# A change to a kernel

A Trainium2 kernel in raw Bass. Each change is traced through the code before it is run; then its result is given, and at the end why.

## The inputs

From the reference program:

~~~python
D_MODEL = 1024
BATCH = 1
SEQ = 2048
DEPTH = 1
DEC_BATCH = 8
DEC_SEQ = 8
PAST_LEN = 16384
PAGE_SIZE = 128
N_MEM = 256
MIX_WIDTH = 2 * D_MODEL
ML_WIDTH = D_MODEL
ML_HEADS = 4
ML_HEAD_DIM = ML_WIDTH // ML_HEADS
CONV_CH = D_MODEL // 2
CONV_K = 3
XA_WIDTH = D_MODEL // 2
XA_HEADS = 4
XA_HEAD_DIM = XA_WIDTH // XA_HEADS
CHUNK = 64
EPS = 1e-6
IN_SIZES = [ML_WIDTH] * 5 + [ML_HEADS, ML_HEADS] + [CONV_CH] * 4 + [XA_WIDTH] * 2
IN_COLS = sum(IN_SIZES)
kernel_name = "hybrid_mlstm_shortconv_memxattn_step"
_drawn_inputs = setup_inputs
def setup_inputs(seed: int = 0) -> dict:
    key = jax.random.key(seed)
    ks = jax.random.split(key, 20)
    nrm = jax.random.normal
    f32 = jnp.float32
    x_prompt = nrm(ks[0], (BATCH, SEQ, D_MODEL), f32)
    x_sample = nrm(ks[1], (DEC_BATCH, DEC_SEQ, D_MODEL), f32)
    state_mlstm_C = 0.05 * nrm(ks[2], (DEPTH, DEC_BATCH, ML_HEADS, ML_HEAD_DIM, ML_HEAD_DIM), f32)
    state_mlstm_n = 0.5 * nrm(ks[3], (DEPTH, DEC_BATCH, ML_HEADS, ML_HEAD_DIM), f32)
    state_mlstm_m = jax.random.uniform(ks[4], (DEPTH, DEC_BATCH, ML_HEADS), f32, 0.0, 4.0)
    state_conv = 0.5 * nrm(ks[5], (DEPTH, DEC_BATCH, CONV_K - 1, CONV_CH), f32)
    cache_mem_k = nrm(ks[6], (DEPTH, DEC_BATCH, N_MEM, XA_HEADS, XA_HEAD_DIM), f32)
    cache_mem_v = nrm(ks[7], (DEPTH, DEC_BATCH, N_MEM, XA_HEADS, XA_HEAD_DIM), f32)
    mem_prompt = nrm(ks[8], (BATCH, N_MEM, D_MODEL), f32)
    g_norm = 1.0 + 0.05 * nrm(ks[9], (DEPTH, D_MODEL), f32)
    w_in = nrm(ks[10], (DEPTH, D_MODEL, IN_COLS), f32) * D_MODEL ** -0.5
    forget_bias = jnp.tile(jnp.linspace(3.0, 6.0, ML_HEADS, dtype=f32), (DEPTH, 1))
    b_if = jnp.concatenate([0.1 * nrm(ks[11], (DEPTH, ML_HEADS), f32),
                            forget_bias + 0.1 * nrm(ks[12], (DEPTH, ML_HEADS), f32)], axis=-1)
    g_head = 1.0 + 0.05 * nrm(ks[13], (DEPTH, ML_WIDTH), f32)
    conv_w = nrm(ks[14], (DEPTH, CONV_K, CONV_CH), f32) * CONV_K ** -0.5
    conv_b = 0.02 * nrm(ks[15], (DEPTH, CONV_CH), f32)
    g_mem = 1.0 + 0.05 * nrm(ks[16], (DEPTH, D_MODEL), f32)
    w_mem_kv = nrm(ks[17], (DEPTH, D_MODEL, 2 * XA_WIDTH), f32) * D_MODEL ** -0.5
    w_out = nrm(ks[18], (DEPTH, MIX_WIDTH, D_MODEL), f32) * MIX_WIDTH ** -0.5
    g_final = 1.0 + 0.05 * nrm(ks[19], (D_MODEL,), f32)
    return {"x_prompt": x_prompt, "x_sample": x_sample,
            "state_mlstm_C": state_mlstm_C, "state_mlstm_n": state_mlstm_n,
            "state_mlstm_m": state_mlstm_m, "state_conv": state_conv,
            "cache_mem_k": cache_mem_k, "cache_mem_v": cache_mem_v,
            "mem_prompt": mem_prompt,
            "g_norm": g_norm, "w_in": w_in, "b_if": b_if, "g_head": g_head,
            "conv_w": conv_w, "conv_b": conv_b, "g_mem": g_mem, "w_mem_kv": w_mem_kv,
            "w_out": w_out, "g_final": g_final}
def setup_inputs(seed=0):
    import zlib
    import numpy as np
    out = dict(_drawn_inputs(seed))
    spreads = {}
    factors = {'g_head': 2.912, 'conv_b': 8.0, 'cache_mem_k': 3.737, 'cache_mem_v': 2.917}
    for name, (base, spread) in spreads.items():
        noise = np.random.default_rng([zlib.crc32(name.encode()), seed]).standard_normal(out[name].shape)
        drawn = base * np.exp(spread * noise) if base else spread * noise
        out[name] = __import__('jax').numpy.asarray(drawn.astype(out[name].dtype))
    for name, factor in factors.items():
        out[name] = (out[name] * factor).astype(out[name].dtype)
    return out
~~~

## The kernel

This version passes the check below. Parts that the changes do not touch are left out, as marked.

~~~python
from contextlib import ExitStack
import concourse.bass as bass
from concourse import mybir
F32 = mybir.dt.float32
F32R = mybir.dt.float32r
ALU = mybir.AluOpType
ACT = mybir.ActivationFunctionType
AX = mybir.AxisListType
P = 128
D = 1024
KD = D // P
T = 2048
DB, DT = 8, 8
TS = DB * DT
TT = T + TS
NT = T // P
H = 4
HD = 256
# ... lines 19 to 28 left out
SQ = 32
# ... lines 30 to 37 left out
def wait(eng, sem, value):
    if isinstance(value, int) and value <= 0:
        return
    eng.wait_ge(sem, value)
def layer(nc, x_prompt, x_sample, st_C, st_n, st_m, st_conv, mem_k, mem_v, mem_prompt,
          g_norm, w_in, b_if, g_head, conv_w, conv_b, g_mem, w_mem_kv, w_out, g_final,
# ... lines 44 to 46 left out
    with ctx:
        S, X, M = (Semaphores(nc, stage) for stage in ("proj", "attend", "recur"))
        ctx.enter_context(nc.allow_non_contiguous_dma(reason="small states and gates change their layout"))
        def dram(name, shape):
            return nc.dram_tensor(name, shape, F32, kind="Internal").ap()
        def sb(c, name, shape, dt=F32, side="left"):
            return c.enter_context(nc.sbuf_tensor(name, shape, dt, side=side))
        w = dict(
            qk=dram("scr_qk", (16, P, TT)), xa=dram("scr_xa", (8, P, TT)), vo=dram("scr_vo", (16, P, TS)), vob=dram("scr_vob", (3, T // SQ, SQ, SQ, SQ)), z=dram("scr_z", (8, P, TT)),
# ... lines 56 to 62 stand in the diff
        ident = sb(ctx, "ident", [P, P])
        columns = gate_columns(lambda *a: sb(ctx, *a))
        def overlay(at, name, shape, dt=F32):
# ... lines 66 to 70 left out
        raw = sb(ctx, "raw", [P, KD, 512])
        work = sb(ctx, "work", [P, 2112])
        xf = overlay(0, "xf", [P, 7, 4, HALF])
# ... lines 74 to 78 left out
        with ExitStack() as c01:
# ... lines 80 to 82 left out
            with ExitStack() as c:
                sb(c, "xl_front", [P, 28 * HALF - (SLOTS + 2) * D])
                rows = sb(c, "rows", [P, SLOTS, D])
# ... lines 86 to 112 left out
def row_bcast(v, n):
    return v.partition_broadcast(n)
HALF = 352
PASS = 2 * HALF
PASSES = TT // PASS
ROW_TILES = [[(PASS * s + max(0, P * i - 64 * (s == 1)), 64 if i == (5, 0, 5)[s] else P) for i in range(6)]
# ... lines 119 to 121 left out
HOME = {(0, 0): A11, (0, 1): A12, (1, 0): S3, (1, 1): A22}
def pieces(s, tile):
    a, n = ROW_TILES[s][tile]
    at = a - PASS * s
    out = []
    for half in range(2):
        lo, hi = max(at, HALF * half), min(at + n, HALF * (half + 1))
        if lo < hi:
            out.append((half, lo - HALF * half, hi - lo, lo - at))
    return out
def x_rows(x_prompt, x_sample, s, tile):
    a, n = ROW_TILES[s][tile]
    return x_prompt[0, a:a + n, :] if a < T else x_sample.rearrange("b t d -> (b t) d")
NR = 8
SLOTS = 7
# ... lines 137 to 139 left out
         ("v", 2), ("z", 1), ("v", 3), ("z", 2), ("o", 0), ("z", 3), ("o", 1), ("zx", 0), ("o", 2), ("zx", 1),
         ("o", 3), ("qx", 0), ("qx", 1)]
PAIRS = [job for job in ORDER if job[0] != "gate"]
# ... lines 143 to 149 stand in the diff
def pair_weights(w_in, kind, i):
    rows = w_in[0].rearrange("(k p) n -> p k n", p=P)
    if kind in ("u", "cv"):
        first, second = {"u": (1, 2), "cv": (0, 3)}[kind]
        return [(slice(P * j, P * (j + 1)), rows[:, :, COL_CV + a * CC + P * i:COL_CV + a * CC + P * (i + 1)])
                for j, a in enumerate((first, second))]
    at = FIRST_COLUMN[kind] + 2 * P * i
    return [(slice(0, 2 * P), rows[:, :, at:at + 2 * P])]
# ... lines 158 to 165 left out
class Counts:
    def __init__(self):
        blocks = pairs = convs = 0
        last = [0] * 7
# ... lines 170 to 210 left out
def project(nc, block, S, X, sb, bank, ident, w, xf, convw, wstage, xh, xl, rows, gmem, junk, raw, work, yh, yl, columns, x_prompt, x_sample,
            g_norm, mem_prompt, g_mem, w_mem_kv, mk_prompt, mv_prompt, w_in, w_out, b_if,
            g_head, conv_w, conv_b, st_conv, st_m, conv_prompt, conv_sample, m_prompt, m_sample):
    wch, wcl = convw[:, 0], convw[:, 1]
    gcol = gmem[:, 0:KD]
# ... lines 216 to 220 left out
    xin = sb("xin2", [P, D])
    gx = sb("gx2", [P, D])
    wkv = (*(stage[:, 0].rearrange("p a n -> p (a n)")[:, 0:D], stage[:, 1].rearrange("p a n -> p (a n)")[:, 0:D]),
           snap.ap().rearrange("p a n -> p (a n)")[:, 0:D])
    memT = work[:, 0:KD * NM].rearrange("p (k s) -> p k s", k=KD)
# ... lines 226 to 231 stand in the diff
    rs = sb("rs2", [P, 6])
    mhalf = sb("mhalf", [P, 1])
    gall = sb("gall", [P, 15, 8])
    graw, gd = gall[:, 0:KD], gall[:, KD:12]
# ... lines 236 to 239 left out
    cst = small[:, 24:88].rearrange("p (b w j) -> p b w j", b=DB, w=2)
    keep = sb("keep", [P, 4, 2])
    cnew = sb("cnew", [P, 1 + DB, 2, 4])
# ... lines 243 to 249 stand in the diff
    ut = work[:, 0:PASS + 2]
    yc = work[:, PASS + 2:2 * PASS + 2]
    th = (work[:, 0:PASS], work[:, PASS + 2:2 * PASS + 2])
    thc = sb("thc", [P, PASS])
    crow = thc[0:72, 0:P]
    srow = gt[0:88, :]
    gst = work[:, 0:HALF]
    N = len(JOBS)
    G = 2 * UNITS_A_PASS + 1
# ... lines 259 to 263 left out
    def row_count(u):
        return P if u < 2 else ROW_TILES[0][u - 2][1]
    def moved(u):
        return sum(1 if x < 2 else len(pieces(0, x - 2)) for x in range(u + 1))
    def backs(u, kh):
        src = bank[2 * (u % 2) + kh].ap().rearrange("p (k n) -> p k n", k=4)
        if u < 2:
            return [(memT[:, 4 * kh:4 * kh + 4, u * P:(u + 1) * P], src)]
        return [(xf[:, HOME[half, kh], :, to:to + n], src[:, :, at:at + n]) for half, to, n, at in pieces(0, u - 2)]
# ... lines 273 to 287 left out
    def turned_tile(q, after):
        s, at = q // UNITS_A_PASS, place(q) - after
        return at // EVERY if s < PASSES - 1 and at >= 0 and at % EVERY == 0 and at // EVERY < 6 else None
    def dest(q, n):
        s, kind, i = JOBS[q]
        c = slice(PASS * s, PASS * (s + 1))
        to, at = {"qk": (w["qk"], 2 * i), "z": (w["z"], 2 * i),
                  "qx": (w["xa"], 2 * i), "zx": (w["xa"], 4 + 2 * i), "cv": (w["yc"], i)}[kind]
        return to[at + n, :, c]
    def store_squares(sp, q, n, sem):
        s, kind, i = JOBS[q]
        f, made = 2 * (i % 4) + n, stage[:, CN.pair[q] % 2, n, :]
        groups = (min(T, PASS * (s + 1)) - PASS * s) // SQ
        to = w["vob"][("v", "o", "qk").index(kind), PASS // SQ * s:PASS // SQ * s + groups]
        for b in range(4):
            sp.dma_start(to[:, :, 4 * f + b, :].rearrange("g i j -> i g j"),
                         made[SQ * b:SQ * (b + 1), 0:SQ * groups].rearrange("p (g j) -> p g j", j=SQ)).then_inc(sem, 16)
        if s == PASSES - 1 and kind != "qk":
            sp.dma_start(w["vo"][8 * (kind == "o") + f], made[:, SQ * groups:PASS]).then_inc(sem, 16)
    def outputs(q):
        p = CN.pair[q] % 2
        return [[stage[:, p, n, HALF * half:HALF * (half + 1)] for half in range(2)] for n in range(2)]
    def before_write(eng, q, n):
        r = CN.pair[q]
# ... lines 312 to 319 stand in the diff
            wait(sp, S["x_turned"], u - SLOTS + 1)
            wait(sp, S["rows_squared"], u - SLOTS + 1)
            src = mem_prompt[0, u * P:(u + 1) * P, :] if u < 2 else x_rows(x_prompt, x_sample, 0, u - 2)
            sp.dma_start(rows[:row_count(u), u % SLOTS, :], src).then_inc(S[f"rows_loaded{u % SLOTS}"], 16)
# ... lines 324 to 330 left out
        sp.dma_start(gx[:, :], row_bcast(g_norm[0], P)).then_inc(S["gain_loaded"], 16)
# ... lines 332 to 339 left out
        for k in range(3, KD):
# ... lines 341 to 343 left out
        for half in range(2):
            sp.dma_start(bif[64 * half:64 * half + 8, :], b_if[0].rearrange("(a b) -> a b", b=1)).then_inc(S["bif_loaded"], 16)
        def load(q):
# ... lines 347 to 352 left out
            for cols, src in pair_weights(w_in, *JOBS[q][1:]):
                sp.dma_start(wraw[:, r % 2, :, cols], src).then_inc(S[f"raw_loaded{r % 2}"], 16)
# ... lines 355 to 381 left out
        def load_x(q):
            i = turned_tile(q, LOADS)
# ... lines 384 to 393 stand in the diff
                r = H * NT + h * DB
                yield tile[r:r + DB, 0:DT], d[h, T:TT].rearrange("(b t) -> b t", t=DT)
        gate_stores = [0]
        def gate_chain(q):
            at = q - G
            if at == 3:
                sp.wait_ge(S["gate_out"], 64 * PASSES)
                sp.wait_ge(S["gate_set"], 5)
                for tile, row in ((gi, 0), (gf, H), (gi2, 8), (gf2, 8 + H)):
# ... lines 403 to 407 left out
            if at == 11:
                sp.wait_ge(S["gate_scanned"], 1)
                sp.dma_start(w["last"][0:1, :].rearrange("a r -> r a"), gF[0:H * NT, P - 1:P]).then_inc(S["last_stored"], 16)
                sp.dma_start(w["last"][1:2, :].rearrange("a r -> r a"), gt[0:H * NT, P - 1:P]).then_inc(S["last_stored"], 16)
            if at == 12:
                sp.wait_ge(S["last_stored"], 32)
                sp.dma_start(fl[:, :], w["last"][0].rearrange("(h c) -> h c", h=H)).then_inc(S["last_loaded"], 16)
                sp.dma_start(gl[:, :], w["last"][1].rearrange("(h c) -> h c", h=H)).then_inc(S["last_loaded"], 16)
            if at == 15:
                sp.wait_ge(S["m_ready"], 1)
                sp.dma_start(m_prompt.rearrange("a b h -> h (a b)"), mn[:, NT - 1:NT]).then_inc(S["gate_stored"], 16)
                sp.dma_start(w["mprev"].rearrange("(h c) -> h c", h=H), mprev[:, :]).then_inc(S["mprev_stored"], 16)
                gate_stores[0] += 1
            if at == 16:
                sp.wait_ge(S["mprev_stored"], 16)
                sp.dma_start(gm[0:H * NT, :], w["mprev"].rearrange("(r a) -> r a", a=1)).then_inc(S["m_loaded"], 16)
            tables = {20: ("negr", gz, "gate_r", 2), 21: ("a", gf, "gate_a", 1), 22: ("em", gt, "gate_em", 1),
                      23: ("g", gi, "gate_scanned", 1), 24: ("ws", gw, "gate_ws_scaled", 1)}
            if at in tables:
# ... lines 427 to 431 left out
                if name == "negr":
                    for h in range(H):
                        r = H * NT + h * DB
                        sp.dma_start(m_sample[0, :, h:h + 1], gF[r:r + DB, DT - 1:DT]).then_inc(S["gate_stored"], 16)
                        gate_stores[0] += 1
                if name == "a":
                    sp.dma_start(w["wc"].rearrange("(r a) -> r a", a=1), gf[:, P - 1:P]).then_inc(S["wc_stored"], 16)
            if at == 23:
                sp.wait_ge(S["wc_stored"], 16)
                sp.dma_start(columns["wcb"][:, :], row_bcast(w["wc"][0:H * NT], P)).then_inc(S["decay_loaded"], 16)
# ... lines 442 to 451 left out
        def next_stage(q):
            if q == N - 2:
                sp.wait_ge(S["post"], CN.posts)
                sources = (w["mkT"], w["xa"][0:H, :, 0:P].rearrange("f p t -> p f t"), w["yc"][:, :, 0:P].rearrange("f p t -> p f t"))
                for (a, b), src in zip(WORK_PARTS, sources):
                    sp.dma_start(work[:, a:b].rearrange("p (h t) -> p h t", h=4), src).then_inc(X["first_inputs"], 16)
# ... lines 458 to 466 left out
        sp.dma_start(srow[24:88, :], st_conv[0].rearrange("b w (j p) -> (b w j) p", p=P)).then_inc(S["small_loaded"], 16)
        for q in range(N):
# ... lines 469 to 474 stand in the diff
            conv_states(q)
            conv_weight(q)
# ... lines 477 to 486 left out
    def _(pool):
        pool.memset(eps[:, :], EPS).then_inc(S["eps_ready"], 1)
        pool.memset(ident[:, :], 0.0).then_inc(S["ident_zero"], 1)
        pool.wait_ge(S["ident_zero"], 1)
        pool.affine_select(out=ident[:, :], in_=ident[:, :], compare_op=ALU.not_equal, fill=1.0, base=0,
# ... lines 492 to 519 left out
        def rstd(q):
            i = turned_tile(q, SQUARES)
            if i is None:
                return
            s = q // UNITS_A_PASS
            pool.wait_ge(S["x_squared"], 2 * (6 * s + i) + 2)
# ... lines 526 to 533 left out
            sync(pool.tensor_scalar(ms[:, c], ms[:, c], 1.0 / D, EPS, ALU.mult, ALU.add))
            pool.tensor_tensor(rs[:, c], ms[:, c], mhalf[:, :], ALU.pow).then_inc(S["x_rstd"], 1)
        def sums(q):
# ... lines 537 to 546 stand in the diff
                             (S4, A12, S2, ALU.subtract))[at]
            pool.tensor_tensor(xf[:, out], xf[:, a], xf[:, b], op).then_inc(S["s_made"], 1)
        combine(0)
# ... lines 550 to 557 left out
    def _(pe):
        def product(q, b, out, first):
            pe.wait_ge(S["w_low"], CN.block[q] + b + 1)
            if place(q) == 0:
                pe.wait_ge(S["x_low"], 7 * (q // UNITS_A_PASS) + b + 1)
            for k in range(4):
                pe.matmul(out, wh[:, b, k, :], xh[:, b, k, :], start=(first and k == 0), stop=False, skip_group_check=True)
                pe.matmul(out, wh[:, b, k, :], xl[:, b, k, :], start=False, stop=False, skip_group_check=True)
                m = pe.matmul(out, wl[:, b, k, :], xh[:, b, k, :], start=False, stop=(k == 3), skip_group_check=True)
# ... lines 567 to 591 stand in the diff
            pe.wait_ge(S["gate_ws_scaled"], 1)
            pe.wait_ge(S["gate_em"], 1)
            pe.wait_ge(S["gate_scanned"], 1)
            pe.wait_ge(S["gate_evacuated"], PASSES)
            for n, tile in enumerate((gi, gw, gt)):
                m = pe.transpose(bank[6][:, n * R96:(n + 1) * R96], tile[:, :], ident[:R96, :R96])
            for j in range(4):
                for n, tile in enumerate((gi, gw, gt)):
                    m = pe.matmul(bank[7][32 * j:32 * j + DT, 8 * n:8 * n + 8], tile[:, 0:DT],
                                  ident[:R96, H * NT:R96].rearrange("p (h i j) -> p j i h", h=H, i=2)[:, j], start=True,
                                  stop=True, skip_group_check=True)
            m.then_inc(S["columns_turned"], 1)
        def turn_small(q):
# ... lines 605 to 608 left out
            pe.transpose(bank[7][:, 0:88], srow, ident[:88, :88]).then_inc(S["small_turned"], 1)
        def turn_states(q):
# ... lines 611 to 614 left out
            pe.transpose(bank[7][0:72, 0:P], cnew.ap().rearrange("p s w j -> p (s w j)"), ident[:, :]).then_inc(S["states_turned"], 1)
# ... lines 616 to 618 left out
        done = [0]
        def key_values(steps):
            for m in range(done[0], done[0] + steps):
                k, st = m // 2, m % 2
                pe.wait_ge(S[f"wkv_loaded{k % 3}"], 16 * (k // 3 + 1))
                for kv in range(2):
                    last = pe.matmul(bank[4 + 2 * st + kv][:, :], memT[:, k, st * P:(st + 1) * P],
                                     wkv[k % 3][:, kv * 512:(kv + 1) * 512], start=(k == 0), stop=(k == KD - 1))
                if st:
                    last.then_inc(S["wkv_used"], 1)
            done[0] += steps
        for u in range(NR):
# ... lines 631 to 633 left out
            else:
                pe.wait_ge(S["rows_normed"], u - 1)
# ... lines 636 to 656 left out
        def turn_mem_keys():
            pe.wait_ge(S["kv_copied"], 4)
            for st in range(2):
                for h in range(H):
                    m = pe.transpose(bank[4 + st][:, h * P:(h + 1) * P], kvs[:, 2 * st, h * P:(h + 1) * P], ident[:, :])
                m.then_inc(S["key_turned"], 1)
        for q in range(N):
# ... lines 664 to 681 left out
                first_scores()
            pe.wait_ge(S["snap"], 4 * r + 3)
            product(q, 4, b, False)
# ... lines 685 to 691 stand in the diff
    @block.scalar
    def _(act):
        def w_high(q, b):
# ... lines 695 to 701 left out
            act.activation(halves(q, b)[0], source(q, b), ACT.Copy).then_inc(S["w_high"], 1)
        def x_high(q, b):
            if first_of_pass(q):
                s = q // UNITS_A_PASS
# ... lines 706 to 708 left out
                act.activation(xh[:, b], xf[:, b], ACT.Copy).then_inc(S["x_high"], 1)
        def evacuate(q, i):
# ... lines 711 to 714 left out
            if i in (0, 1, 2, 4):
# ... lines 716 to 721 left out
                act.activation(snap[:, n, :], g if n == 1 else b, ACT.Copy).then_inc(S["snap"], 1)
        def gates_back(q):
            s, kind, _ = JOBS[q]
            if kind == "gate":
                act.wait_ge(S["gates_summed"], s + 1)
# ... lines 727 to 756 left out
        def gate_chain(q):
            at = q - G
            if at == 7:
                act.wait_ge(S["gate_abs"], 1)
                act.activation(gt[:, :], gt[:, :], ACT.Exp, scale=-1.0).then_inc(S["gate_exp"], 1)
                act.wait_ge(S["gate_exp"], 1)
                act.activation(gt[:, :], gt[:, :], ACT.Ln, bias=1.0).then_inc(S["gate_log"], 1)
            if at == 19:
                act.wait_ge(S["gate_r"], 2)
                act.activation(gf[:, :], gz[:, :], ACT.Exp, bias=gm[:, 0:1]).then_inc(S["gate_a"], 1)
                act.activation(gt[:, :], gF[:, :], ACT.Exp, scale=-1.0).then_inc(S["gate_em"], 1)
                act.activation(gw[:, :], gi[:, :], ACT.Exp, bias=gz[:, P - 1:P]).then_inc(S["gate_ws"], 1)
            if at == 24:
                act.wait_ge(S["columns_turned"], 1)
                for n, name in enumerate(("gc", "wsc", "emc")):
                    act.activation(columns[name][:, :, :], bank[6][:, n * R96:n * R96 + H * NT].rearrange("p (h c) -> p h c", h=H),
                                   ACT.Copy).then_inc(S["columns_made"], 1)
                act.wait_ge(S["gate_set"], 7)
                for j in range(4):
                    rows = slice(32 * j, 32 * j + DT)
                    act.activation(columns["sg"][rows], bank[7][rows, 0:24].rearrange("p (n i h) -> p n i h", n=3, i=2),
                                   ACT.Copy).then_inc(S["columns_made"], 1)
        def small_back(q):
            if q == 3:
                act.wait_ge(S["small_turned"], 1)
                act.activation(small[:, :], bank[7][:, 0:88], ACT.Copy).then_inc(S["small_ready"], 1)
                act.activation(work[:, 2104:2112], bank[7][:, 0:8], ACT.Copy).then_inc(S["small_ready"], 1)
            if q == G + 19:
                act.wait_ge(S["states_turned"], 1)
                act.activation(crow, bank[7][0:72, 0:P], ACT.Copy).then_inc(S["crow_ready"], 1)
        def conv_weight(q):
            at = q - G - 4
            if at >= 0 and at % 6 == 0 and at // 6 < 4:
                k = at // 6
                act.wait_ge(S["wstage_loaded"], 16 * (k + 1))
                act.activation(wch[:, k, :], wstage[:, :], ACT.Copy).then_inc(S["wc_high"], 1)
        def squares(q):
            i = turned_tile(q, SQUARES)
            if i is None:
                return
            s = q // UNITS_A_PASS
            n = ROW_TILES[s + 1][i][1]
# ... lines 799 to 821 stand in the diff
            wait(act, S["rows_squared"], u)
            act.activation(junk[:n, :], rows[:n, u % SLOTS, :], ACT.Square, accum_out=ss1[:n, c]).then_inc(S["rows_squared"], 1)
            act.wait_ge(S["rows_squared"], u + 1)
            act.activation(sd1[:n, c], ss1[:n, c], ACT.Sqrt, scale=1.0 / D, bias=eps[:n, :]).then_inc(S["std_ready"], 1)
        def rows_back(u):
            act.wait_ge(S["x_turned"], u + 1)
            for dst, src in backs(u, 0):
                act.activation(dst, src, ACT.Copy).then_inc(S["back0"], 1)
        def first_high(b):
            if b in (S1, S2, S3, S4):
                act.wait_ge(S["s_ready"], {S1: 1, S2: 2, S3: 3, S4: 4}[b])
            else:
                act.wait_ge(S["back0"], moved(NR - 1))
                act.wait_ge(S["back1"], moved(NR - 1))
            act.activation(xh[:, b], xf[:, b], ACT.Copy).then_inc(S["x_high"], 1)
        act.dma_start(gcol, g_mem[0].rearrange("(k p) -> p k", p=P)).then_inc(S["gm_loaded"], 16)
        act.wait_ge(S["eps_ready"], 1)
        act.activation(sd1[:, 0:1], eps[:, :], ACT.Sqrt).then_inc(S["sqrt_table"], 1)
        act.wait_ge(S["sqrt_table"], 1)
        for u in range(NR):
# ... lines 842 to 852 left out
        def memory_out(q, i):
# ... lines 854 to 857 left out
            if q == 0 and i == 3:
                act.wait_ge(S["wkv_used"], KD)
                act.wait_ge(S["rstd_ready"], 2)
                for n in range(4):
                    act.activation(kvs[:, n, :], bank[4 + n][:, :], ACT.Copy, scale=rs1[:, n // 2:n // 2 + 1]).then_inc(S["kv_copied"], 1)
# ... lines 863 to 868 left out
            if q == 1 and i == 0:
                for st in range(2):
                    act.wait_ge(S["key_turned"], st + 1)
                    act.activation(mkT[:, :, st * P:(st + 1) * P], bank[4 + st].ap().rearrange("p (h s) -> p h s", h=H),
                                   ACT.Copy).then_inc(S["mkT_ready"], 1)
                act.wait_ge(S["mkT_ready"], 2)
                act.dma_start(w["mkT"], mkT).then_inc(S["kv_stored"], 16)
        def next_stage(q, i):
            if q != N - 1:
                return
            if i == 1:
                act.wait_ge(X["first_inputs"], 48)
                act.activation(yh[:, 0:4, :], yc0, ACT.Copy).then_inc(X["cv_high"], 1)
# ... lines 882 to 887 left out
        for q in range(N):
            for i in range(7):
# ... lines 890 to 893 left out
                w_high(*next_block(q, i))
                x_high(q + 1, i)
# ... lines 896 to 902 stand in the diff
            gate_chain(q)
        for i in range(3):
# ... lines 905 to 907 left out
    def _(dve):
# ... lines 909 to 917 left out
        def x_low(q, b):
            if first_of_pass(q):
                s = q // UNITS_A_PASS
                dve.wait_ge(S["x_high"], 7 * s + b + 1)
                dve.tensor_tensor(xl[:, b], xf[:, b], xh[:, b].bitcast(F32), ALU.subtract).then_inc(S["x_low"], 1)
        def evacuate(q, i):
# ... lines 924 to 928 left out
            out, src, add, n = {3: (c11, h, 0, 0), 5: (c12, g, 2, 1), 6: (c21, h, 3, 0)}[i]
# ... lines 930 to 932 left out
            dve.tensor_tensor(out, src, snap[:, add, :], ALU.add).then_inc(S["out_dve"], 1)
# ... lines 934 to 1024 left out
        def gate_chain(q, i):
# ... lines 1026 to 1030 left out
            if (at, i) == (6, 2):
                ch.sync()
                dve.scalar_tensor_tensor(gt[:, :], gf[:, :], -1.0, gf[:, :], ALU.mult, ALU.max).then_inc(S["gate_abs"], 1)
# ... lines 1034 to 1038 left out
            if (at, i) == (10, 1):
                ch.sync()
                ch.step(dve.tensor_tensor_scan(gF[:, :], gf[:, :], gz[:, :], 0.0, ALU.add, ALU.add))
            if (at, i) == (10, 2):
                ch.sync()
                ch.step(dve.tensor_tensor(gi[:, :], gi[:, :], gF[:, :], ALU.subtract))
            if (at, i) == (10, 4):
                ch.sync()
                dve.tensor_tensor_scan(gt[:, :], gi[:, :], gz[:, :], -3.0e38, ALU.max, ALU.add).then_inc(S["gate_scanned"], 1)
            if (at, i) == (14, 1):
                dve.wait_ge(S["last_loaded"], 32)
                ch.step(dve.tensor_tensor_scan(mn[:, :], gl[:, :], fl[:, :], 0.0, ALU.max, ALU.add))
                ch.step(dve.memset(mprev[:, :], 0.0))
            if (at, i) == (14, 2):
                ch.sync()
                dve.tensor_copy(mprev[:, 1:NT], mn[:, 0:NT - 1]).then_inc(S["m_ready"], 1)
            if (at, i) == (18, 1):
                dve.wait_ge(S["m_loaded"], 16)
                ch.step(dve.tensor_scalar(gt[:, :], gt[:, :], gm[:, 0:1], None, ALU.max))
            if (at, i) == (18, 2):
                ch.sync()
                dve.tensor_scalar(gz[:, :], gt[:, :], -1.0, None, ALU.mult).then_inc(S["gate_r"], 1)
                dve.tensor_tensor(gF[:, :], gF[:, :], gt[:, :], ALU.add).then_inc(S["gate_r"], 1)
# ... lines 1062 to 1088 stand in the diff
        dve.memset(columns["sg"][:, 2:3], 1.0).then_inc(S["gate_set"], 1)
        def norm_rows(u):
            n, c = row_count(u), slice(u, u + 1)
            dve.wait_ge(S["std_ready"], u + 1)
            dve.reciprocal(rs1[:n, c], sd1[:n, c]).then_inc(S["rstd_ready"], 1)
# ... lines 1094 to 1096 left out
            if u == 2:
                dve.wait_ge(S["gain_loaded"], 16)
            dve.scalar_tensor_tensor(rows[:n, u % SLOTS, :], rows[:n, u % SLOTS, :], rs1[:n, c], gx[:n, :],
                                     ALU.mult, ALU.mult).then_inc(S["rows_normed"], 1)
        def memory_back(u):
            dve.wait_ge(S["x_turned"], u + 1)
            dve.wait_ge(S["gm_loaded"], 16)
            for kh in range(2):
                (dst, src), = backs(u, kh)
                dve.tensor_tensor(dst, src, gcol[:, 4 * kh:4 * kh + 4].unsqueeze(2).broadcast_to([P, 4, P]),
                                  ALU.mult).then_inc(S[f"back{kh}"], 1)
        def rows_back(u):
            dve.wait_ge(S["x_turned"], u + 1)
            for dst, src in backs(u, 1):
                dve.tensor_copy(dst, src).then_inc(S["back1"], 1)
        def first_low(b):
            dve.wait_ge(S["x_high"], b + 1)
            dve.tensor_tensor(xl[:, b], xf[:, b], xh[:, b].bitcast(F32), ALU.subtract).then_inc(S["x_low"], 1)
        def combine_rows(b):
# ... lines 1116 to 1118 left out
            else:
                dve.wait_ge(S["back0"], moved(NR - 1))
                dve.wait_ge(S["back1"], moved(NR - 1))
            first, second, op = ((S3, A22, ALU.add), (S1, A11, ALU.subtract), (A11, S3, ALU.subtract), (A12, S2, ALU.subtract))[at]
            dve.tensor_tensor(xf[:, b], xf[:, first], xf[:, second], op).then_inc(S["s_ready"], 1)
# ... lines 1124 to 1169 left out
        for q in range(N):
            for i in range(7):
                evacuate(q, i)
                next_stage(q, i)
                post(q - 1, i)
                gate_chain(q, i)
# ... lines 1176 to 1184 stand in the diff
            post(N - 1, i)
TILES = NT + 1
SAMPLE_JOBS = {7: 0, 11: 1}
# ... lines 1188 to 1198 left out
def load_squares(sp, w, n, tile, t, sem):
    g = P // SQ
# ... lines 1201 to 1203 left out
def attend(nc, block, before, S, overlay, bank, w, ident, raw, work, convw, area, nT, mask, smask, kv, late_w, res, yh, yl, wmh, wml, gh,
           mem_k, mem_v, mv_prompt, w_out, x_prompt, x_sample, st_n):
# ... lines 1206 to 1235 left out
    at = {job: n for n, job in enumerate(jobs)}
# ... lines 1237 to 1242 left out
    x_rows = x_prompt[0]
# ... lines 1244 to 1252 left out
    def _(sp):
# ... lines 1254 to 1265 left out
        def load_x(t):
            if t < TILES:
                wait(sp, S[f"acc_stored{t % 2}"], 16 * (t // 2))
                src = tile_rows(x_rows, t) if t < NT else x_smp
                sp.dma_start(res[0:width(t), t % 2, :], src).then_inc(S[f"x_loaded{t % 2}"], 16)
# ... lines 1271 to 1283 left out
        for t in range(NT):
# ... lines 1285 to 1292 left out
            if t == 2:
                sp.dma_start(sxa[:, :, :], w["xa"][:, :, T:TT].rearrange("f p t -> p f t")).then_inc(S["s_xa_loaded"], 16)
# ... lines 1295 to 1323 left out
    def _(pe):
# ... lines 1325 to 1356 left out
        def weigh_values(n):
            kind, t = jobs[n]
            pe.wait_ge(S["pT_ready"], 2 * n + 2)
            wait(pe, S["xa_gated"], sum(k == "t" for k, _ in jobs[:n]))
            wait(pe, S["s_pv_copied"], sum(k == "s" for k, _ in jobs[:n]))
# ... lines 1362 to 1446 left out
    def _(act):
        def wx_high(k):
            act.wait_ge(S[f"wx_loaded{(k - 4) // 2}"], 32)
            act.activation(wxh[k], late_weights(raw)[:, k - 4, :], ACT.Copy).then_inc(S["wx_high"], 1)
        def conv_high(t):
            if t < TILES:
                wait(act, S[f"yc_loaded{t % 2}"], 16 * ((t + 1) // 2))
                wait(act, S["cv_used"], t)
                act.activation(yh[:, 0:4, 0:width(t)], yc[t % 2][:, :, 0:width(t)], ACT.Copy).then_inc(S["cv_high"], 1)
        def xa_high(t):
# ... lines 1457 to 1461 left out
            act.activation(yh[:, 4:8, 0:width(t)], xst[:, :, :] if t < NT else sy[:, :, :], ACT.Copy).then_inc(S["xa_high"], 1)
# ... lines 1463 to 1470 left out
        def p_back(n):
            wait(act, S["pv_summed"], sum(k == "t" for k, _ in jobs[:n]))
            wait(act, S["s_pv_summed"], sum(k == "s" for k, _ in jobs[:n]))
            for i in range(2):
                act.wait_ge(S["p_turned"], 2 * n + i + 1)
                act.activation(pT[:, 2 * i:2 * i + 2, :, :],
                               bank[TURN[i]].ap().rearrange("p (h s t) -> p h s t", h=2, s=2), ACT.Copy).then_inc(S["pT_ready"], 1)
# ... lines 1478 to 1486 left out
        def wm_high(k):
            if 0 <= k < KM:
# ... lines 1489 to 1491 left out
                act.activation(wmh[:, k, :], wst[k % 2], ACT.Copy, scale=gh[:, k:k + 1]).then_inc(S["wm_high"], 1)
# ... lines 1493 to 1503 left out
        for t in range(TILES):
# ... lines 1505 to 1513 left out
            for n in todo:
# ... lines 1515 to 1517 left out
                else:
# ... lines 1519 to 1521 left out
                    act.activation(pvs.rearrange("p j e -> p (j e)"), bank[PV][:, :], ACT.Copy).then_inc(S["s_pv_copied"], 1)
            if t == 0:
                load_keys(0)
                act.wait_ge(S["s_n_turned"], 1)
                act.activation(nT[:, :, :], bank[SPARE][:, 0:2 * DB * H].rearrange("p (d r) -> p d r", d=2),
                               ACT.Copy).then_inc(S["s_n_copied"], 1)
    @block.vector
    def _(dve):
# ... lines 1530 to 1550 left out
        def xa_low(t):
            dve.wait_ge(S["xa_high"], t + 1)
            src = xst[:, :, :] if t < NT else sy[:, :, :]
# ... lines 1554 to 1584 left out
        def add(t):
            r = slice(0, width(t))
            dve.wait_ge(S[f"x_loaded{t % 2}"], 16 * (t // 2 + 1))
# ... lines 1588 to 1639 left out
def recur(nc, block, before, S, overlay, bank, w, ident, raw, last_y, work, wide, syhl, area, nT, mask, smask, columns, late_w, res, yh, yl,
# ... lines 1641 to 1666 left out
    so, gf = overlay(8224, "m_s_o", [P, 2, HD]), overlay(10272, "m_gf", [P, D])
    acc = (overlay(46080, "m_acc0", [P, D]), overlay(50176, "m_acc1", [P, D]), overlay(14368, "m_acc2", [P, D]))
    few = overlay(32768, "m_few", [P, 64])
    half, den, rden, ssq, msq, rinv, coef = (few[:, H * i:H * (i + 1)] for i in range(7))
# ... lines 1671 to 1688 left out
        return sum(back_of(x) is not None for x in range(t))
# ... lines 1690 to 1731 left out
    def _(sp):
# ... lines 1733 to 1798 left out
        sp.dma_start(gf[:, :], row_bcast(g_final, P)).then_inc(S["gf_loaded"], 16)
# ... lines 1800 to 1834 left out
    def _(pool):
# ... lines 1836 to 1861 left out
        def power(ready, value, ss, ms, out, scale, done):
# ... lines 1863 to 1867 left out
            pool.tensor_tensor(out, ms, half[:, 0:n], ALU.pow).then_inc(S[done], 1)
        def out_norm(t):
            power("out_squared", t + 1, oss[:, t:t + 1], oms[:, t:t + 1], ors[:, t:t + 1], 1.0 / D, "out_rstd")
        def half_norm(t, squared, begun, mean, done):
# ... lines 1872 to 1874 left out
            pool.tensor_tensor(ors[:, t:t + 1], osl[:, 2 * (NT - t) + 1:2 * (NT - t) + 2], half[:, 0:1], ALU.pow).then_inc(S[done], 1)
# ... lines 1876 to 2117 left out
    def _(act):
# ... lines 2119 to 2225 left out
        def last_square(n):
            act.wait_ge(S["res_added"], 2 * (NT - 1) + n + 1)
            to = (oss[:, NT - 1:NT], osl[:, 2:3])[n]
# ... lines 2229 to 2231 left out
        for n in range(2):
            act.wait_ge(S["s_folded"], n + 1)
            to = (oss[0:TS, NT:TILES], osl[0:TS, 0:1])[n]
# ... lines 2235 to 2502 left out
~~~

## The check

Each version is built for the chip and then run in the instruction-level simulator with its race detector on. The run must end, and the outputs must be finite and agree with the reference within bounds. A version can fail by a data race, a semaphore race, a deadlock, NaN or inf, wrong values, a read of memory that it has not written, or a refusal by the build. The simulator fills memory that was never written with NaN and refuses most reads of bytes that still belong to an earlier tile.

## Change 1, to the kernel above

~~~diff
--- before.py
+++ after.py
@@ -56,7 +56,7 @@
             yc=dram("scr_yc", (4, P, TT)), acc=dram("scr_acc", (TT + TS, D)),
             gate=dram("scr_gate", (16, TT)), negr=dram("scr_negr", (H, TT)),
             a=dram("scr_a", (H, TT)), g=dram("scr_g", (H, TT)), ws=dram("scr_ws", (H, TT)),
-            em=dram("scr_em", (H, TT)), last=dram("scr_last", (2, H * NT)), mprev=dram("scr_mprev", (H * NT,)),
+            em=dram("scr_em", (H, TT)), last=dram("scr_last", (2, H * NT)), mprev=dram("scr_mprev", (H * NT,)), rate=dram("scr_rate", (2 * 6, P)),
             mkT=dram("scr_mkT", (P, H, NM)),
             wc=dram("scr_wc", (H * NT + H * DB,)))
         bank = [ctx.enter_context(nc.psum_tensor(f"bank{i}", [P, 512], F32)) for i in range(8)]
@@ -143,7 +143,7 @@
 UNITS_A_PASS = len(ORDER)
 JOBS = [(s, kind, i) for s in range(PASSES) for kind, i in ORDER]
 FIRST_COLUMN = {"qk": COL_QK, "v": COL_TM, "o": COL_TM + D, "z": COL_TM + 2 * D, "qx": COL_XA, "zx": COL_XA + 512}
-LOADS, SQUARES, NORMS, BACKS, SUMS = 3, 4, 5, 6, 27
+LOADS, SQUARES, RATES, SPREADS, TURNS, SCALES, SUMS = 3, 4, 5, 6, 6, 7, 28
 EVERY = 4
 def raw_pairs(raw):
     return raw.ap().rearrange("p k n -> p (k n)").rearrange("p (r k n) -> p r k n", r=2, k=KD)
@@ -226,6 +226,7 @@
     kvs = work[:, 0:2048].rearrange("p (i n) -> p i n", i=4)
     mkT = xin[:, :].rearrange("p (h s) -> p h s", h=H)
     ss1, sd1, rs1 = (sb(n, [P, NR]) for n in ("ss1", "sd1", "rs1"))
+    gxc = sd1[:, 0:KD]
     eps = sb("eps", [P, 1])
     ss = sb("ss2", [P, 6, 2])
     ms = sb("ms2", [P, 6])
@@ -243,7 +244,10 @@
     us = sb("us", [P, DB, 10])
     bif = sb("bif", [P, 1])
     R96 = H * NT + H * DB
-    gi, gf, gF, gt, gz, gw = (sb(n, [R96, P]) for n in ("gi", "gf", "gF", "gt", "gz", "gw"))
+    gi, gf, gF = (sb(n, [R96, P]) for n in ("gi", "gf", "gF"))
+    rate = sb("rate", [P, P])[:, :]
+    gt = rate[0:R96, :]
+    gz, gw = (sb(n, [R96, P]) for n in ("gz", "gw"))
     gi2, gf2 = gF, gw
     gm = sb("gm1", [R96, 1])
     fl, gl, mn, mprev = (sb(n, [H, NT]) for n in ("fl", "gl", "mn", "mprev"))
@@ -312,8 +316,10 @@
         p = r % 2
         wait(eng, S[f"stored{p}{n}"], CN.stored[q][n])
         wait(eng, S["post"], CN.posted[q - 1][0] if q else 0)
-    def turned_before(s, i):
-        return sum(len(pieces(x + 1, j)) for x in range(s + 1) for j in range(6) if (x, j) < (s, i))
+    def x_squares(n):
+        return gx[:, 0:KD * n].rearrange("p (k t) -> p k t", k=KD)
+    def tile_pieces(s, i):
+        return sum(len(pieces(x + 1, j)) for x in range(s + 1) for j in range(6) if (x, j) <= (s, i))
     @block.sync
     def _(sp):
         def load_rows(u):
@@ -384,10 +390,32 @@
             if i is not None:
                 s = q // UNITS_A_PASS + 1
                 a, n = ROW_TILES[s][i]
-                wait(sp, S["x_turned2"], 6 * (s - 1) + i)
+                wait(sp, S["x_squared"], 2 * (6 * (s - 1) + i))
                 if s == 1 and i == 0:
                     sp.wait_ge(S["kv_stored"], 80)
-                sp.dma_start(xin[:n, :], x_rows(x_prompt, x_sample, s, i)).then_inc(S["x_loaded"], 16)
+                    sp.wait_ge(S["rows_normed"], NR - 2)
+                    sp.dma_start(gxc, g_norm[0].rearrange("(k p) -> p k", p=P)).then_inc(S["gain_turned"], 16)
+                rows = x_rows(x_prompt, x_sample, s, i)
+                sp.dma_start(xin[:n, :], rows).then_inc(S["x_loaded"], 16)
+                wait(sp, S["x_turned2"], 2 * (tile_pieces(s - 1, i) - len(pieces(s, i))))
+                for f in range(4):
+                    sp.dma_start(x_squares(n)[SQ * f:SQ * (f + 1)].rearrange("p k (g c) -> p k g c", c=SQ),
+                                 rows.rearrange("(g r) (k f c) -> f r k g c", r=SQ, f=4, c=SQ)[f]).then_inc(S["x_squares_loaded"], 16)
+        def spread_rate(q):
+            i = turned_tile(q, RATES)
+            if i is not None:
+                s = q // UNITS_A_PASS
+                n = ROW_TILES[s + 1][i][1]
+                sp.wait_ge(S["x_rstd"], 6 * s + i + 1)
+                sp.dma_start(w["rate"][6 * s + i:6 * s + i + 1, 0:n].rearrange("a t -> t a"), rs[:n, i:i + 1]).then_inc(S["rate_stored"], 16)
+            i = turned_tile(q, SPREADS)
+            if i is not None:
+                s = q // UNITS_A_PASS
+                if s == i == 0:
+                    sp.wait_ge(S["small_turned"], 1)
+                sp.wait_ge(S["rate_stored"], 16 * (6 * s + i + 1))
+                wait(sp, S["x_back"], KD * (tile_pieces(s, i) - len(pieces(s + 1, i))))
+                sp.dma_start(rate, row_bcast(w["rate"][6 * s + i], P)).then_inc(S["rate_loaded"], 16)
         def by_head(d, tile):
             for h in range(H):
                 yield tile[h * NT:(h + 1) * NT, :], d[h, 0:T].rearrange("(c t) -> c t", t=P)
@@ -469,6 +497,7 @@
             if q + 2 < N and q:
                 load(q + 2)
             load_x(q)
+            spread_rate(q)
             next_stage(q)
             store(q - 1)
             gate_chain(q)
@@ -537,10 +566,8 @@
             s, at = q // UNITS_A_PASS, place(q) - SUMS
             if s >= PASSES - 1 or not 0 <= at < 4:
                 return
-            done = sum(len(pieces(x + 1, i)) for x in range(s + 1) for i in range(6))
             if at == 0:
-                pool.wait_ge(S["x_back0"], done)
-                pool.wait_ge(S["x_back1"], done)
+                pool.wait_ge(S["x_back"], KD * tile_pieces(s, 5))
             else:
                 pool.wait_ge(S["s_made"], 4 * s + at)
             out, a, b, op = ((S1, S3, A22, ALU.add), (S2, S1, A11, ALU.subtract), (S3, A11, S3, ALU.subtract),
@@ -567,25 +594,15 @@
             m.then_inc(S["product"], 1)
         def gates(q):
             s = q // UNITS_A_PASS
-            wait(pe, S["x_back0"], sum(len(pieces(x, i)) for x in range(1, s + 1) for i in range(6)))
-            wait(pe, S["x_back1"], sum(len(pieces(x, i)) for x in range(1, s + 1) for i in range(6)))
-            if s == 0:
+            if s:
+                pe.wait_ge(S["x_back"], KD * tile_pieces(s - 1, 5))
+            else:
                 pe.wait_ge(S["gd_ready"], 1)
             for k in range(4):
                 for j, (at, x) in enumerate(((0, A11), (4, A12), (0, S1), (KD, A22))):
                     m = pe.matmul(bank[6][32 * j:32 * j + 32, 0:HALF], gate_weights[:, 8 * (at + k):8 * (at + k) + 32],
                                   xf[:, x, k, :], start=(k == 0), stop=(k == 3), skip_group_check=True)
             m.then_inc(S["gates_summed"], 1)
-        def turn(q):
-            i = turned_tile(q, NORMS)
-            if i is None:
-                return
-            s = q // UNITS_A_PASS
-            n = ROW_TILES[s + 1][i][1]
-            pe.wait_ge(S["x_normed"], 6 * s + i + 1)
-            for k in range(KD):
-                m = pe.transpose(bank[6 + k // 4][:, (k % 4) * P:(k % 4) * P + n], xin[:n, k * P:(k + 1) * P], ident[:n, :n])
-            m.then_inc(S["x_turned2"], 1)
         def turn_columns(q):
             if q != G + 22:
                 return
@@ -685,7 +702,6 @@
             product(q, 5, g, False)
             pe.wait_ge(S["out_dve"], 3 * r + 1)
             product(q, 6, h, True)
-            turn(q)
             turn_small(q)
             turn_states(q)
             turn_columns(q)
@@ -799,23 +815,9 @@
             act.wait_ge(S["pool_set"], 2)
             act.wait_ge(S["x_loaded"], 16 * (6 * s + i + 1))
             wait(act, S["x_rstd"], 6 * s + i)
-            done = turned_before(s, i)
-            wait(act, S["x_back0"], done)
-            wait(act, S["x_back1"], done)
             for half in range(2):
                 act.activation(bank[6 + half][:n, :], xin[:n, 512 * half:512 * (half + 1)], ACT.Square,
                                accum_out=ss[:n, i, half:half + 1]).then_inc(S["x_squared"], 1)
-        def back(q):
-            i = turned_tile(q, BACKS)
-            if i is None:
-                return
-            s = q // UNITS_A_PASS
-            act.wait_ge(S["x_turned2"], 6 * s + i + 1)
-            wait(act, S["x_high"], 7 * (s + 1) if s else 0)
-            wait(act, S["x_low"], 7 * (s + 1))
-            src = bank[6].ap().rearrange("p (k n) -> p k n", k=4)
-            for half, to, n, at in pieces(s + 1, i):
-                act.activation(xf[:, HOME[half, 0], :, to:to + n], src[:, :, at:at + n], ACT.Copy).then_inc(S["x_back0"], 1)
         def square_rows(u):
             n, c = row_count(u), slice(u, u + 1)
             act.wait_ge(S[f"rows_loaded{u % SLOTS}"], 16 * (u // SLOTS + 1))
@@ -896,7 +898,6 @@
                 if i == 3:
                     small_back(q)
                     squares(q)
-                    back(q)
                 if i == 5:
                     conv_weight(q)
             gates_back(q)
@@ -1062,27 +1063,32 @@
             if (at, i) == (20, 1):
                 dve.wait_ge(S["gate_ws"], 1)
                 dve.tensor_scalar(gw[:, :], gw[:, :], K_SCALE, None, ALU.mult).then_inc(S["gate_ws_scaled"], 1)
-        def norm(q):
-            i = turned_tile(q, NORMS)
+        def turn_squares(q):
+            i = turned_tile(q, TURNS)
             if i is None:
                 return
             s = q // UNITS_A_PASS
-            n = ROW_TILES[s + 1][i][1]
+            xsq = x_squares(ROW_TILES[s + 1][i][1])
+            dve.wait_ge(S["x_squares_loaded"], 64 * (6 * s + i + 1))
+            wait(dve, S["x_high"], 7 * (s + 1) if s else 0)
+            dve.wait_ge(S["gates_summed"], s + 1)
+            for half, to, n, at in pieces(s + 1, i):
+                for kh in range(2):
+                    dve.transpose(xf[:, HOME[half, kh], :, to:to + n], xsq[:, 4 * kh:4 * kh + 4, at:at + n]).then_inc(S["x_turned2"], 1)
+        def scale_rows(q, kh):
+            i = turned_tile(q, SCALES)
+            if i is None:
+                return
+            s = q // UNITS_A_PASS
             if s == i == 0:
-                dve.wait_ge(S["gain_loaded"], 16)
-            dve.wait_ge(S["x_rstd"], 6 * s + i + 1)
-            dve.scalar_tensor_tensor(xin[:n, :], xin[:n, :], rs[:n, i:i + 1], gx[:n, :], ALU.mult,
-                                     ALU.mult).then_inc(S["x_normed"], 1)
-        def back(q):
-            i = turned_tile(q, BACKS)
-            if i is None:
-                return
-            s = q // UNITS_A_PASS
-            dve.wait_ge(S["x_turned2"], 6 * s + i + 1)
-            dve.wait_ge(S["gates_summed"], s + 1)
-            src = bank[7].ap().rearrange("p (k n) -> p k n", k=4)
+                dve.wait_ge(S["gain_turned"], 16)
+            dve.wait_ge(S["rate_loaded"], 16 * (6 * s + i + 1))
+            dve.wait_ge(S["x_turned2"], 2 * tile_pieces(s, i))
             for half, to, n, at in pieces(s + 1, i):
-                dve.tensor_copy(xf[:, HOME[half, 1], :, to:to + n], src[:, :, at:at + n]).then_inc(S["x_back1"], 1)
+                for k in range(4):
+                    x = xf[:, HOME[half, kh], k, to:to + n]
+                    dve.scalar_tensor_tensor(x, x, gxc[:, 4 * kh + k:4 * kh + k + 1], rate[:, at:at + n], ALU.mult,
+                                             ALU.mult).then_inc(S["x_back"], 1)
         for tile, value in ((gi, MASKED), (gf, 0.0), (gz, 0.0), (gi2, 0.0), (gf2, 0.0)):
             dve.memset(tile[:, :], value).then_inc(S["gate_set"], 1)
         dve.memset(columns["sg"][:, 0:2], 0.0).then_inc(S["gate_set"], 1)
@@ -1176,9 +1182,9 @@
                 if i == 0:
                     conv_weight(q)
                 if i == 3:
-                    back(q)
-                if i == 4:
-                    norm(q)
+                    turn_squares(q)
+                if i in (4, 5):
+                    scale_rows(q, i - 4)
                 w_low(*next_block(q, i))
                 x_low(q + 1, i)
         for i in range(7):
~~~

### Trace

1. Hunks in diff order.
- `rate=dram("scr_rate", (2 * 6, P))` is a new internal DRAM tensor: 12 rows of 128.
- Constants: `RATES` 5, `SPREADS` and `TURNS` 6, `SCALES` 7, `SUMS` 27 to 28.
- `gxc = sd1[:, 0:KD]` aliases the first-pass deviations.
- `gt` becomes `rate[0:R96, :]` of a `[P, P]` tile.
- `x_squares(n)` views `gx`; `tile_pieces` replaces `turned_before`.
- SP: `load_x` gains `gxc` and four square loads; new `spread_rate`.
- Pool: `sums` waits on `x_back`.
- PE: `gates` waits on `x_back`; `turn` goes, with banks 6 and 7 as its output.
- ACT: `squares` loses two waits; `back` goes.
- DVE: `norm` and `back` become `turn_squares` and `scale_rows`.

2. Space. The old `gt` was `[96, P]` and the new tile is `[P, P]`: 512 bytes a partition either way. `gxc` and `x_squares` are aliases. Nothing grows.

3. Does `tile_pieces` count correctly? It sums `pieces(x + 1, j)` for pairs up to and including (s, i). `load_x` has already added 1 to s, so `tile_pieces(s - 1, i) - len(pieces(s, i))` counts the pieces before the current tile. `spread_rate` uses the raw s with `pieces(s + 1, i)`, the same quantity. On the first trip both are 0 and `wait` returns.

4. Is the transposed layout right? Source element [r, k, g, c] of group f is x[32g + r, 128k + 32f + c], put at partition 32f + r, column (k, 32g + c). A 32×32 block transpose gives partition 32f + c, column 32g + r: feature 128k + 32f + c, token 32g + r. This needs pieces cut at multiples of 32. PASS is 704 = 22·32 and HALF is 352 = 11·32. Pass-1 tiles start at 0, 64, 192 and so on, pass-2 tiles at multiples of 128. The tile crossing 352 in pass 1 starts at 320, so it splits as 32 and 96. Every cut fits, and the VectorE transpose works in 32×32 blocks according to the Trainium skill's DVE page.

5. Gain and factor. `gxc[p, k]` is g[128k + p]. `scale_rows` uses column 4kh + k on `HOME[half, kh]`, block k, which is the right feature. `rate[:, at:at + n]` is indexed by token within the tile. The scalar is `[P, 1]` in SBUF, and both tensors start at partition 0, so no quadrant mismatch arises.

6. Who frees `gx` and `sd1`? Before the first load SP waits `rows_normed >= NR - 2`, that is 6. Rows u = 2 to 7 give exactly six increments, and the last follows every read of `gx` by `norm_rows`. The reciprocal of `sd1` precedes each; lines 1094 to 1096, which would show its wait, are left out. Later tiles wait on `x_turned2` for all earlier transposes, two per piece, matching the two `kh` trips.

7. Can `x_squares_loaded` be met by mixed DMAs? Four DMAs give 64 per tile. The next four are issued only after `x_turned2` of the earlier tiles, which DVE raises after seeing the full count. Counts of two tiles cannot mix. `rate_stored` is waited one unit after each store, so it cannot mix either. `rate_loaded` is closed by the `x_back` wait: 8 increments per piece (2 kh × 4 k) against KD = 8.

8. Does `gt` collide with `rate`? `srow` shares it early; SP waits `small_turned` before the first spread. The last spread belongs to pass index 1, place 26. The gate chain starts at G = 2·UNITS_A_PASS + 1, and `gt` is rewritten whole at (6, 2) on DVE, after DVE's own reads of `rate`.

9. PSUM after the removals. ACT `squares` still writes banks 6 and 7 as scratch. The next pass's `gates` writes bank 6 after `x_back`, which follows `rate_loaded`, `rate_stored`, `x_rstd` and `x_squared`. That chain orders PE behind ACT. The wait removed from `squares` only guarded the transposes, which are gone.

10. `xf` overwrites. `turn_squares` waits `gates_summed >= s + 1` and `x_high`, 7·(s+1) for s > 0. For s = 0 `first_low` on DVE has already waited through `x_high` 7. The `x_low` reads are on DVE itself, and its waits on `product` cover them, since PE waits `x_low` before the products of the pass's first unit. `sums` begins at place 28, after scaling at 27, and its wait is KD·`tile_pieces(s, 5)`.

11. Does SP block itself? At place 3 + 4i it waits for transposes of the previous tile, at place 2 + 4i. At 6 + 4i it waits for scaling at 3 + 4i. `load(q + 2)` precedes `load_x` and `spread_rate`, so weights stay ahead. No cycle is seen.

12. `xin` reuse. SP waits `x_squared` 2·(earlier tiles), and ACT `squares` is now the only reader, so the removed `x_turned2` guard is not needed. Column i of `rs` is rewritten in the next pass only after SP has waited for that column's `rate_stored`.

13. Who writes every byte that the spread reads? The store is `w["rate"][6 * s + i:6 * s + i + 1, 0:n]` from `rs[:n, i:i + 1]`. The load is `row_bcast(w["rate"][6 * s + i], P)`, the whole row of 128. For s = 0, i = 0 the tile is `ROW_TILES[1][0]`, whose n is 64, because `(5, 0, 5)[1]` is 0. The store fills elements 0 to 63 and the load reads 0 to 127. No printed line writes elements 64 to 127 of row 0. The row belongs to a tensor of kind "Internal", new in this change, with no memset. The same happens at s = 1, i = 5, row 11, where n is again 64.

14. Where do those values go? Their destination is `rate[:, 64:128]`. The piece for row 0 is at = 0, n = 64, so `scale_rows` reads only columns 0 to 63, and the next spread overwrites the rest. Outputs therefore stay finite. The read of unwritten DRAM by the DMA remains, on every schedule.

15. Is the square load's pattern legal? Its source has four steps, r, k, g, c, of which r and k merge (1024 = 8 × 128). The Trainium skill does not state a dimension limit for a plain DMA, so no finding rests on it.

16. Weighing. Ordering, counts, layout and banks close. The fault left is the 128-wide broadcast of a row with only 64 elements written, met at the first spread and independent of timing. Some doubt remains because the unwritten half is copied but never computed with. The forecast is a failure through a read of never-written memory.

Verdict before the run: it reads memory that it has not written, or goes out of bounds (chance of passing: 35 in 100).

### Result

The version produced NaN or inf.

~~~text
NonfiniteError: scr_rate has 8192 nan elements, 50%
~~~

## Trying a fix

Steps 13 and 14 found it. `scr_rate` is the tensor; its broadcast of one 128-element row to 128 partitions makes 16384 elements. A 64-row tile leaves 64 × 128 = 8192 of them unwritten, the 50% of the message. The spread must stop at `n`; row 11 needs the same.

~~~diff
--- before.py
+++ after.py
@@ -416,5 +416,6 @@
                 sp.wait_ge(S["rate_stored"], 16 * (6 * s + i + 1))
                 wait(sp, S["x_back"], KD * (tile_pieces(s, i) - len(pieces(s + 1, i))))
-                sp.dma_start(rate, row_bcast(w["rate"][6 * s + i], P)).then_inc(S["rate_loaded"], 16)
+                n = ROW_TILES[s + 1][i][1]
+                sp.dma_start(rate[:, 0:n], row_bcast(w["rate"][6 * s + i, 0:n], P)).then_inc(S["rate_loaded"], 16)
         def by_head(d, tile):
             for h in range(H):
~~~

The load now covers exactly the elements that the store wrote, and every piece in `scale_rows` lies inside those `n` columns. No semaphore count or space total changes. The old message came at the first spread, so the block transposes, the in-place scaling and the later reuse of `rate` as `gt` may still hide a second fault. Their counts and layout close on the printed lines, which makes a pass likely. Chance of passing: 83 in 100.

The patched version passed the check.

The pass bears out that the reported NaN came from an unwritten tail. The message reports one broadcast, and by the code the patch stops the spread at `n` for both 64-row tiles. The patched version was not run on a chip. The patch cures the fault, adds no wait, and keeps the DRAM round trip and every overlap. The forecast's "The old message came at the first spread" is an inference: the message names no row. No other printed load of `w["rate"]` needs mending.

## Why change 1 failed

The deciding rule is the stated check: the simulator fills memory that was never written with NaN, and a DMA copy out of such F32 DRAM fails even where no computation uses the result. Before the change, `norm` took `rs[:n, i:i + 1]` straight from SBUF with `:n` on every operand, so no scratch row had a tail.

By the code a chip would not be harmed: `scale_rows` reads only `rate[:, at:at + n]`, within columns 0 to 63 for these tiles.

The trace in hindsight. Step 13 decided the case, and step 14 rightly kept the values out of `scale_rows`.

At least one step is false. Step 12 says "ACT `squares` is now the only reader" of `xin`. `mkT` is a view of `xin`, and `act.dma_start(w["mkT"], mkT)` reads it too; `sp.wait_ge(S["kv_stored"], 80)` guards that.

Step 6 leaned on left-out lines for the wait on the reciprocal's result, and step 10's `first_low` claim on calls not printed. Step 15's doubt about the four-step source is settled for the build and simulator, since the patched version keeps that DMA and passes.

To carry over. When a change passes a vector through a new DRAM scratch row and broadcasts it back, compare the stored length with the loaded length for every tile, the short ones first. A read of the unwritten tail fails this check even if no later instruction uses it.
